# A change to a kernel

A Trainium2 kernel in raw Bass. Each change is traced through the code before it is run; then its result is given, and at the end why.

## The inputs

From the reference program:

~~~python
D_MODEL = 1024
BATCH = 1
SEQ = 512
DEPTH = 2
MEM_LEN = 256
Q_BLOCK = 128
NSA_Q_BLOCK = 32
N_BUCKETS = 32
MAX_DISTANCE = 128
RMS_EPS = 1e-6
ROPE_THETA = 10000.0
NEG_INF = -1e30
D_FF = 2816
A_HEADS = 8
A_KV = 2
A_GRP = A_HEADS // A_KV
A_DH = 64
CMP_LEN = 32
CMP_STRIDE = 16
SLC_LEN = 64
SLC_TOP = 16
WIN = 512
FORCE_BONUS = 1e3
B_HEADS = 8
B_DH = 64
IDX_HEADS = 8
IDX_DH = 32
IDX_TOPK_MAX = 256
C_HEADS = 8
C_Q_RANK = 256
C_KV_RANK = 128
C_DN = 64
C_DR = 32
C_DV = 64
D_HEADS = 4
D_DH = 64
D_DV = 128
X_HEADS = 4
X_DH = 128
N_BIAS_HEADS = A_HEADS + B_HEADS + D_HEADS
EV_SIZES = (A_HEADS * A_DH, 6 * A_KV * A_DH, 3 * A_HEADS,
            B_HEADS * B_DH, B_DH, B_DH, IDX_HEADS * IDX_DH, IDX_DH, IDX_HEADS)
EV_IN = sum(EV_SIZES)
EV_OUT = A_HEADS * A_DH + B_HEADS * B_DH
OD_SIZES = (C_Q_RANK, C_KV_RANK, C_DR, D_HEADS * 2 * D_DH, D_HEADS * 2 * D_DH, D_HEADS * D_DV)
OD_IN = sum(OD_SIZES)
OD_OUT = C_HEADS * C_DV + D_HEADS * D_DV
~~~

The reference program's inputs, by name, type and shape:

~~~text
x: float32 [1, 512, 1024]
mem: float32 [1, 256, 1024]
rel_bias_table: float32 [32, 20]
norm_pre: float32 [2, 4, 1024]
norm_post: float32 [2, 4, 1024]
mem_norm: float32 [2, 1024]
ffn_wg: float32 [2, 2, 1024, 2816]
ffn_wu: float32 [2, 2, 1024, 2816]
ffn_wd: float32 [2, 2, 2816, 1024]
ev_w_in: float32 [1, 1024, 2240]
ev_cmp_pe: float32 [1, 2, 32, 64]
ev_cmp_w: float32 [1, 2, 32, 64, 64]
ev_w_out: float32 [1, 1024, 1024]
od_w_in: float32 [1, 1024, 1952]
od_q_norm: float32 [1, 256]
od_kv_norm: float32 [1, 128]
od_w_uq: float32 [1, 256, 768]
od_w_ukv: float32 [1, 128, 1024]
od_lambda: float32 [1, 4, 64]
od_subln: float32 [1, 128]
od_w_out: float32 [1, 1024, 1024]
xa_wq: float32 [2, 1024, 512]
xa_wkv: float32 [2, 1024, 1024]
xa_wo: float32 [2, 512, 1024]
~~~

## The kernel

This version passes the check below. Parts that the changes do not touch are left out, as marked.

~~~python
import math
import numpy as np
import concourse.bass as bass
from concourse import mybir
F32, F32R, BF16, I32 = mybir.dt.float32, mybir.dt.float32r, mybir.dt.bfloat16, mybir.dt.int32
ACT, ALU, AXIS = mybir.ActivationFunctionType, mybir.AluOpType, mybir.AxisListType
P = 128
D, T, MEM, DFF, DEPTH = 1024, 512, 256, 2816, 2
KC = D // P
NT = T // P
MT = MEM // P
FC = DFF // P
BUCKETS, MAX_DIST = 32, 128
A_HEADS, B_HEADS, C_HEADS, D_HEADS, X_HEADS = 8, 8, 8, 4, 4
BIAS_HEADS = A_HEADS + B_HEADS + D_HEADS
DH, IDX_HEADS, IDX_DH, TOPK = 64, 8, 32, 128
# ... lines 17 to 19 left out
DN, DR, DV = 64, 32, 128
# ... lines 21 to 24 left out
LINE = T + P - 1
# ... lines 26 to 29 left out
HALF = (slice(0, T // 2), slice(T // 2, T))
# ... lines 31 to 35 left out
TAIL_POOL, TAIL_DVE = (1, 3, 5), (0, 2, 4, 6, 7)
N_LOGIT, N_PROB, N_PROBT = 3, 5, 3
IDX_RING = 4
# ... lines 39 to 46 stand in the diff
LAST_RSQRT = {(6, 0): 2, (6, 1): 2, (6, 2): 2, (7, 0): 4}
DOWN_TILES = (8, 7, 7)
EV_IN, OD_IN = 19, 16
IQ, IK, VG, KB, QB, KCMP, VCMP, KS, VS, KW, VW, QA = 0, 2, 3, 4, 5, 9, 10, 11, 12, 13, 14, 15
# ... lines 51 to 93 left out
def build(nc, a):
    UNIT, CHUNK, N_UNITS = plan()
# ... lines 96 to 98 left out
    class Region:
        def __init__(self, at):
            self.at = at
        def put(self, name, shape, dt):
            size = int(np.prod(shape[1:])) * (2 if dt == BF16 else 4)
            t = nc.alloc_sbuf_tensor_at(name, shape, dt, offset=self.at)
            self.at += -(-size // LINE_BYTES) * LINE_BYTES
            assert self.at <= nc.sbuf_usable_end, (name, self.at)
            return t
# ... lines 108 to 134 left out
    at_var = keep.at
# ... lines 136 to 138 left out
    gate = [m.put(f"gate{j}", [P, T], F32) for j in range(2)]
# ... lines 140 to 145 left out
    ev = m.put("ev_proj", [P, EV_IN, T], F32)
# ... lines 147 to 152 left out
    at = m.at
    ev_sets = m.put("ev_sets", [P, N_SETS, SET], F32)
    m.at = at + 9 * 4 * T
    vc_odd = m.put("v_cmp_odd", [P, P], F32)
    cmp_stat = m.put("cmp_stat", [P, 3, NT, 2], F32)
    m.at = at + 10 * 4 * T
    cmp_probT = m.put("cmp_probT", [P, NT * P // 2], F32)
    m.at = at + 11 * 4 * T
    n = Region(at)
    cmp_w = n.put("cmp_w", [P, 2, CMP_LEN // 2, DH], F32)
    cmp_x = n.put("cmp_x", [P, 2, CMP_LEN // 2, 2, N_CMP], F32)
    vcT = n.put("v_cmpT", [DH, 2, N_CMP], F32)
# ... lines 165 to 169 left out
    at = m.at
    n = Region(at + 6144)
# ... lines 172 to 180 stand in the diff
    dv = m.put("diff_v", [P, D_HEADS, NT, P], F32)
    od_bufs = attention_buffers(m, "od")
# ... lines 183 to 186 left out
    at = m.at
    od_strip = [m.put(f"od_strip{j}", [P, T], F32) for j in range(3)]
    n = Region(at)
# ... lines 190 to 192 left out
    at = m.at
    diff_o = m.put("diff_o", [P, D_HEADS, T], F32)
    diff_sq = m.put("diff_sq", [P, D_HEADS, T], F32)
    od_y = Region(at).put("od_y", [P, KC, T], F32)
    mla_sets = Region(at_od + (OD_IN + D_HEADS) * 4 * T).put("mla_sets", [P, N_SETS, SET], F32)
    n = Region(at_od)
# ... lines 199 to 201 left out
    m = Region(at_var)
# ... lines 203 to 219 left out
    lines_dram = nc.dram_tensor("bias_lines", [BIAS_HEADS, LINE + 1], F32, kind="Internal").ap()
    line_rows = nc.dram_tensor("bias_line_rows", [BIAS_HEADS, P, LINE + 1], F32, kind="Internal").ap()
    bank = [nc.alloc_psum_tensor(f"bank{b}", [P, 512], F32) for b in range(8)]
    B_STAT, B_RT = 4, 5
    B_T, B_O = (6, 7), (3, 4)
# ... lines 225 to 230 left out
    def bank_of(name, c, half=0):
        kind = name.rstrip("0123")
        if kind in ("up", "ev_in", "od_in") and c == R:
# ... lines 234 to 241 left out
        half, c = divmod(i, KC)
# ... lines 243 to 249 left out
    B_S = [(0, 1, 2, 5), (0, 1, 2, 5), (2, 5), (0, 1, 2), (0, 1, 2, 5)]
    sems = {}
    def sem(name):
        sems.setdefault(name, nc.alloc_semaphore(name))
        return sems[name]
# ... lines 255 to 259 left out
    chunk_out = sem("chunk_out")
# ... lines 261 to 283 left out
    krope_in = sem("krope_in")
    k_hi_done = sem("k_hi_done")
# ... lines 286 to 291 stand in the diff
    exp_done = sem("exp_done")
    probT_done = sem("probT_done")
# ... lines 294 to 297 left out
    idx_done = sem("idx_done")
    relu_done = sem("relu_done")
# ... lines 300 to 306 stand in the diff
    job_scaled = sem("job_scaled")
    bank_turned = sem("bank_turned")
    bank_copied = [sem(f"bank_copied{b}") for b in range(3)]
# ... lines 310 to 344 left out
    for kind, k in [("pre", 0), ("post", 1), ("pre", 1), ("mem", 0), ("post", 2), ("pre", 2), ("post", 3), ("pre", 3),
                    ("post", 4), ("pre", 4), ("post", 5), ("pre", 5), ("cq", 0), ("ckv", 0), ("sub", 0), ("mem", 1),
                    ("post", 6), ("pre", 6), ("post", 7), ("pre", 7), ("post", 8)]:
# ... lines 348 to 357 left out
    for kind, k in [("post", 1), ("mem", 0), ("post", 2), ("post", 3), ("post", 4), ("post", 5), ("mem", 1), ("post", 6),
                    ("post", 7), ("post", 8)]:
# ... lines 360 to 379 left out
    STRIPS = {0: (ev_heads, ev_strip, [sem(f"ev_strip_in{j}") for j in range(4)], 2),
              2: (list(range(A_HEADS + B_HEADS, BIAS_HEADS)), od_strip, [sem(f"od_strip_in{j}") for j in range(3)], 1)}
    EV_POS = {h: k for k, h in enumerate(ev_heads)}
    def kind_of(job):
        phase, (kind, h, i) = job
# ... lines 385 to 388 left out
        s.update(sums=None, opens=True, closes=True, turns=True)
        if kind.startswith("diff"):
            e = int(kind[-1])
            s.update(q=od[64 * e:64 * e + DH, DQ + h, q], k=od[64 * e:64 * e + DH, DK + h, 0:w], strip=h,
                     v=[dv[:, h, j, :] for j in range(i + 1)], parts=[(0, w, od_strip[h % 3][:, off:off + w], None)],
                     out=(h, slice(0, P), q), turns=e > 0, sums=diff_sum[:, 0, NT * h + i:NT * h + i + 1])
        else:
            s.update(q=xq[:, h, q], k=xkv[:, h, :], scale=-P ** -0.5, w=MEM, blocks=MT,
                     v=[xv[:, h, j, :] for j in range(MT)], parts=[(0, MEM, zero[:, 0:1].to_broadcast([P, MEM]), None)],
                     out=(h, slice(0, P), q), strip=None)
# ... lines 399 to 403 left out
    BUFS = [None, x_bufs, od_bufs, None, x_bufs]
    INFO = [[kind_of((p, job)) for job in jobs] for p, jobs in enumerate(JOBS)]
    n_turns = 0
    for infos in INFO:
        for n, info in enumerate(infos):
            info["turn"] = n_turns
            n_turns += info["turns"]
            after = infos[n + 1]["out"][0] if n + 1 < len(infos) else None
# ... lines 412 to 427 stand in the diff
            job.update(q=mla_q[0:DN + DR, h, tok], k=mla_k[0:DN + DR, h, 0:w],
                       v=[mla_v[:, j, DN * h:DN * h + DN] for j in range(i + 1)])
        job["bias"] = od_causal[:, off:off + w] if kind == "mla" else ev_strip[k % 4][:, off:off + w]
        return job
    GROUPS = {}
    n_bank = n_drain = n_exp = n_coef = n_scaled = n_turn_bank = n_out = n_cmp = 0
    n_copied = [0, 0, 0]
    for phase, names in attention_groups().items():
        GROUPS[phase] = []
        drained, n_quad = [0, 0, 0], 0
        for n, (kind, f, short) in enumerate(names):
            g = dict(kind=kind, f=f, short=short, opens=n == 0 or names[n - 1][1] != f,
                     ends=n + 1 == len(names) or names[n + 1][1] != f)
            g.update(bank0=n_bank, drain0=n_drain, exp0=n_exp, coef0=n_coef, scaled0=n_scaled, turn0=n_turn_bank,
                     out0=n_out, copied0=tuple(n_copied), drained=tuple(drained))
            if kind == "cmp":
                g.update(banks=[[]], n=n_cmp, strip=2 * f + 1)
                n_cmp, n_bank, n_drain, n_exp, n_turn_bank, n_out = (n_cmp + 1, n_bank + 1, n_drain + 1, n_exp + 1,
                                                                     n_turn_bank + 1, n_out + 1)
# ... lines 447 to 458 stand in the diff
                    n_copied[b] += 1
                g.update(set=(ev_sets if phase == 0 else mla_sets)[:, n_quad % N_SETS, :],
# ... lines 461 to 469 stand in the diff
    quad_stat = [t[:].rearrange("p j k -> p (j k)") for t in (neg_max, row_sum, coef)]
    cmp_max, cmp_sum, cmp_coef = (cmp_stat[:, k, :, :] for k in range(3))
    fill_of, fill_end, n_fill = [], {}, 8 * OD_FIRST
    for at_step, count in enumerate(OD_FILL):
        fill_of.append([divmod(n, KC) for n in range(n_fill, n_fill + count)])
# ... lines 475 to 484 left out
    def strip_group(phase, s, size):
        return max(info["strip"] // size for info in INFO[phase][:s + 1])
# ... lines 487 to 506 stand in the diff
            def load(j, src, cols):
                sp.dma_start(raw[j][:, 0:cols], src).then_inc(raw_loaded[j], 16)
# ... lines 509 to 565 left out
        def _(pool):
# ... lines 567 to 569 left out
            def split(j, cols, u, loaded, free):
# ... lines 571 to 576 left out
                pool.tensor_tensor(w_lo[j][:, 0:cols], raw[j][:, 0:cols], w_hi[j][:, 0:cols].bitcast(F32),
                                   ALU.subtract).then_inc(split_done, 1)
# ... lines 579 to 620 left out
            def projection(name, n, s):
# ... lines 622 to 625 left out
                elif s:
# ... lines 627 to 635 left out
            def q_parts(k0, k1):
                if k0 == 0:
# ... lines 638 to 656 stand in the diff
                    pool.wait_ge(chunk_out, CHUNK["ev_in"] + VCMP + 1)
                    pool.wait_ge(aux_in, AUX["ev"])
                kv, g, odd = n // 4, n // 2 % 2, n % 2
                e = slice(DH * g, DH * g + DH)
                proj = ev[e, (KCMP, VCMP)[kv], :]
                blocks = bass.AP(proj.tensor, proj.offset + odd,
                                 [list(proj.ap[0]), [2, CMP_LEN // 2], [CMP_STRIDE, N_CMP]])
# ... lines 664 to 681 stand in the diff
                    pool.wait_ge(group_coef, g["coef0"] + 1)
                    rate = gates[:, :, 3 * g["f"]:3 * g["f"] + 13:12]
# ... lines 684 to 687 left out
            def cmp_shift(s):
                g = GROUPS[0][s]
                pool.wait_ge(job_drained, g["drain0"] + 1)
                pool.tensor_tensor(cmp_prob[:], cmp_logit[:], cmp_max.unsqueeze(3).to_broadcast([P, NT, 2, GC]),
                                   ALU.subtract).then_inc(cmp_shifted, 1)
            def quad_attention(phase, hooks):
                groups = GROUPS[phase]
                for s in range(len(groups) + 1):
                    if s:
                        scale(phase, s - 1)
                    if s < len(groups) and groups[s]["kind"] == "cmp":
                        cmp_shift(s)
                        pool.wait_ge(cmp_shifted, groups[s]["n"] + 1)
                    if s in hooks:
                        if s and groups[s - 1]["kind"] == "cmp":
                            pool.wait_ge(cmp_scaled, groups[s - 1]["n"] + 1)
                        pool.wait_ge(job_drained, groups[s]["drain0"] + 1)
                        hooks[s]()
            def even_projection():
                for k in range(R):
                    straight(UNIT["ev_in"] + k)
                pre_norm_halves(1)
                for k in range(R, EV_IN):
                    straight(UNIT["ev_in"] + k)
                    if k >= EV_IN - 4:
                        pool.wait_ge(split_done, UNIT["ev_in"] + k + 1)
                        cmp_tokens(2 * (k - EV_IN + 4))
# ... lines 715 to 724 stand in the diff
            units(UNIT["ev_out"], KC, 2)
            for n in range(2):
                if n == 1:
# ... lines 728 to 734 left out
                    for k in range(4):
                        rows = slice(DR * k, DR * k + DR)
                        pool.tensor_tensor(mla_q[DN:DN + DR, k, :], rope_x[0][rows, :], rope_x[1][rows, :],
# ... lines 738 to 755 left out
        def _(pe):
# ... lines 757 to 949 left out
            def attention(phase, hooks={}):
# ... lines 951 to 953 left out
                def logit(s):
                    j, info = j0 + s, infos[s]
                    banks = B_S[phase]
                    if s >= len(banks):
                        pe.wait_ge(logit_done, j - len(banks) + 1)
                    if phase == 2 and s == 1:
                        pe.wait_ge(mla_ready, 3)
                    if phase in (1, 4) and (s < len(banks) or s % NT == 0):
                        name = f"xq{0 if phase == 1 else 1}"
                        last = max(s // NT, (banks[s] - CHUNK[name]) % R if s < 3 else 0)
                        pe.wait_ge(chunk_out, CHUNK[name] + last + 1)
# ... lines 965 to 982 left out
                def output(s):
# ... lines 984 to 987 left out
                    chunk, features, tokens = info["out"]
                    pe.wait_ge(probT_copied, t + 1)
                    if chunk >= 2 and tokens.start == 0:
                        if phase == 2:
                            pe.wait_ge(sub_sq, chunk - 1)
                        else:
                            pe.wait_ge(lo_done, SPLIT[OUT_KEY[phase]] + chunk - 1)
# ... lines 995 to 1008 left out
            def quad_attention(phase, hooks={}):
                groups = GROUPS[phase]
                def logits(s):
                    g = groups[s]
                    if g["kind"] == "cmp":
                        if s == 0:
                            pe.wait_ge(rows_done, V_ROWS["ev_v"] + 2 + 2)
                            pe.wait_ge(chunk_out, CHUNK["ev_in"] + EV_IN - 2)
                        else:
                            pe.wait_ge(job_drained, g["drained"][0])
                        for i in range(NT):
# ... lines 1020 to 1037 stand in the diff
                            pe.wait_ge(chunk_out, CHUNK["ukv"] + k + 1)
                        if phase == 3 and s == 1 and b == 0:
                            pe.wait_ge(q_nope, 4 + 4 + R)
                            pe.wait_ge(chunk_out, CHUNK["ukv"] + R)
# ... lines 1042 to 1062 stand in the diff
                        pe.wait_ge(rows_done, V_ROWS["ev_v"] + 2 + 7)
                    for b, jobs in enumerate(g["banks"]):
                        if g["copied0"][b]:
                            pe.wait_ge(bank_copied[b], g["copied0"][b])
                        out = bank[QB_TURN[b]]
                        if g["kind"] == "cmp":
# ... lines 1069 to 1072 left out
                        for job in jobs:
                            pe.wait_ge(job_scaled, g["scaled0"] + g["jobs"].index(job) + 1)
                            for k in range(job["i"] + 1):
                                to, frm = job["bank_cols"].start + P * k, job["cols"].start + P * k
                                mm = pe.transpose(out[:, to:to + P], g["set"][:, frm:frm + P], ident[:])
                        mm.then_inc(bank_turned, 1)
                def output(s):
                    g = groups[s]
# ... lines 1081 to 1085 left out
                    if g["kind"] == "cmp":
                        pe.wait_ge(bank_copied[0], g["copied0"][0] + 1)
                        for i in range(NT):
                            mm = pe.matmul(to[:, P * i:P * i + P], (vc, vc_odd)[i % 2][:],
                                           cmp_probT[:, P * (i // 2):P * (i // 2) + P], start=i == 0, stop=False,
                                           skip_group_check=True)
                        mm.then_inc(group_out, 1)
# ... lines 1093 to 1103 stand in the diff
                                frm = job["cols"].start + P * k
                                mm = pe.matmul(to[job["rows"], job["tok"]], job["v"][k], g["probT"][:, frm:frm + P],
                                               start=g["opens"] and at == 0 and k == 0,
                                               stop=g["ends"] and k == last, skip_group_check=True)
                                if at and k == last:
                                    mm.then_inc(group_out, 1)
                n = len(groups)
# ... lines 1111 to 1119 left out
            def out_projection(name, s, mem, heads, order):
# ... lines 1121 to 1124 left out
                for k, tile in enumerate(order):
# ... lines 1126 to 1150 left out
            def even_mixer(s):
# ... lines 1152 to 1162 left out
                def index_logits(n):
# ... lines 1164 to 1166 left out
                    for j in range(4):
                        e = slice(IDX_DH * j, IDX_DH * j + IDX_DH)
                        pe.matmul(bank[4 + j][:, 0:P * (i + 1)], ev[e, IQ + first // 4, P * i:P * i + P],
                                  ev[e, IK, 0:P * (i + 1)], start=True, stop=True).then_inc(idx_done, 1)
# ... lines 1171 to 1181 left out
                for k, src in enumerate((VS, VW)):
                    pe.wait_ge(chunk_out, c0 + src + 1)
                    turn_rows("ev_v", k, ev[:, src, :], NT)
                pe.wait_ge(aux_in, AUX["ev"])
                for kv in range(2):
                    pe.wait_ge(cmp_x_done, 4 * kv + 4)
# ... lines 1188 to 1233 left out
            def odd_mixer(s):
# ... lines 1235 to 1274 left out
                def value_rows(i):
                    tok = slice(P * i, P * i + P)
# ... lines 1277 to 1329 left out
        def _(act):
# ... lines 1331 to 1376 left out
            def first_half(s, name, y, c):
                src = bank[bank_of(name, c)][:, HALF[0]]
# ... lines 1379 to 1381 left out
            def last_square(s, name, c):
                src = bank[bank_of(name, c, 1)][:, HALF[1]]
# ... lines 1384 to 1399 left out
            def squares(s, name, y, n0=0, n1=KC):
                key = ("post", s)
                last_unit = UNIT[name] + LAST_UNITS[name.rstrip("0123")]
                for c in range(n0, n1):
                    src = y[:, c, :]
                    if c == KC - 1:
                        act.wait_ge(unit_done, last_unit)
                        src = bank[(CHUNK[name] + c) % R][:]
# ... lines 1408 to 1439 left out
            def copy_rows(key, k, dst, tiles, frm=None):
                n = TURN[key] + k
                act.wait_ge(turned, n + 1)
                src = bank[B_T[n % 2] if frm is None else frm][:, 0:P * tiles].rearrange("p (i t) -> p i t", i=tiles)
                act.activation(dst, src, ACT.Copy).then_inc(rows_done, 1)
            def load_strip(phase, k):
                heads, bufs, strip_in, _ = STRIPS[phase]
                src = bass.AP(line_rows.tensor, P * (LINE + 1) * heads[k] + P - 1, [[LINE, P], [1, T]])
# ... lines 1448 to 1451 left out
            def attention(phase, hooks={}, early={}):
                infos, j0 = INFO[phase], JOB0[phase]
                logits, _, probTs = BUFS[phase]
                if phase in STRIPS:
                    heads, bufs, _, size = STRIPS[phase]
# ... lines 1457 to 1483 left out
                def output_leaves(s):
                    f = infos[s]["out"][0]
                    act.wait_ge(pv_done, infos[s]["turn"] + 1)
                    src = bank[B_O[f % 2]]
# ... lines 1488 to 1490 left out
                    else:
                        act.activation(h_hi[:, f, :], src[:], ACT.Copy).then_inc(hi_done, 1)
# ... lines 1493 to 1503 left out
            def quad_attention(phase, hooks={}):
                groups = GROUPS[phase]
                def exp(s, n):
                    g = groups[s]
                    act.wait_ge(job_drained, g["drain0"] + n + 1)
# ... lines 1509 to 1515 left out
                def copy(s, b):
# ... lines 1517 to 1522 left out
                    else:
                        jobs = g["banks"][b]
                        to, w = g["probT"][:, jobs[0]["cols"].start:jobs[-1]["cols"].stop], jobs[-1]["bank_cols"].stop
                    act.activation(to, bank[QB_TURN[b]][:, 0:w], ACT.Copy).then_inc(bank_copied[b], 1)
# ... lines 1527 to 1531 left out
                def high(s):
                    g = groups[s]
                    act.wait_ge(group_out, g["out0"] + 2)
                    act.activation(h_hi[:, g["f"], :], bank[B_O[g["f"] % 2]][:], ACT.Copy).then_inc(hi_done, 1)
# ... lines 1536 to 1560 left out
            def memory(n, split_key):
# ... lines 1562 to 1564 left out
                for c in range(KC):
                    g = G_MEM + KC * n + c
                    act.activation(mem_hi[:, c, :], mem_sb[:, c, :], ACT.Copy, scale=gains[:, g:g + 1]).then_inc(hi_done, 1)
# ... lines 1568 to 1571 left out
            def memory_r(n):
                act.wait_ge(r_turned, SQ["mem", n]["rt"] + 1)
                act.activation(r_mem[:], bank[B_RT][:, 0:MEM], ACT.Copy).then_inc(r_copied, 1)
            def even_mixer(s):
# ... lines 1576 to 1583 left out
                act.activation(gates[:], ev_v[:, 2, :, DH:DH + 3 * A_HEADS], ACT.Exp, scale=-1.0).then_inc(gate_exp, 1)
                for k in range((NT - 1) * IDX_HEADS):
                    i = 1 + k // IDX_HEADS
                    act.wait_ge(idx_done, k + 1)
                    if k >= IDX_RING:
                        act.wait_ge(idx_added, k - IDX_RING + 1)
                    act.activation(relu[k % IDX_RING][:, 0:P * (i + 1)], bank[4 + k % 4][:, 0:P * (i + 1)],
# ... lines 1591 to 1607 stand in the diff
                act.wait_ge(cmp_done, 1)
                for g in range(2):
                    act.activation(kc[DH * g:DH * g + DH, GC * g:GC * g + N_CMP], bank[4][0:DH, N_CMP * g:N_CMP * g + N_CMP],
                                   ACT.Copy).then_inc(rows_done, 1)
                act.wait_ge(cmp_done, 2)
                act.activation(vcT[:], bank[5][0:DH, 0:2 * N_CMP], ACT.Copy).then_inc(rows_done, 1)
                act.wait_ge(cmp_done, 3)
                for g in range(2):
                    cols = slice(DH * g, DH * g + DH)
                    for at, to in ((GC * g, vc), (DH + GC * g, vc_odd)):
                        act.activation(to[at:at + N_CMP, cols], bank[4][0:N_CMP, P + DH * g:P + DH * g + DH],
                                       ACT.Copy).then_inc(rows_done, 1)
# ... lines 1620 to 1629 left out
            def odd_mixer(s):
# ... lines 1631 to 1639 left out
                for k in range(2):
                    act.wait_ge(mla_ready, k + 1)
                    act.activation(cq_hi[:, k, :], od[:, CQ + k, :], ACT.Copy).then_inc(hi_done, 1)
                copy_rows("dv", 0, dv[:, 0, :, :], NT)
                act.wait_ge(mla_ready, 3)
                act.activation(ckv_hi[:], od[:, CKV, :], ACT.Copy).then_inc(hi_done, 1)
# ... lines 1646 to 1654 left out
                for i in range(1, NT):
                    act.wait_ge(v_made, i)
                    act.activation(mla_v[:, i, :], bank[4 + i][:], ACT.Copy).then_inc(q_nope, 1)
                for k in range(4):
                    up_ready(act, 1, k)
                    src = bank[(b0 + k) % R]
                    act.activation(mla_q[0:DN, 2 * k + 1, :], src[DN:P, :], ACT.Copy).then_inc(chunk_out, 1)
                    act.activation(mla_q[0:DN, 2 * k, :], src[0:DN, :], ACT.Copy).then_inc(q_nope, 1)
                act.wait_ge(v_made, NT)
                act.activation(mla_v[:, 0, :], bank[4][:], ACT.Copy).then_inc(q_nope, 1)
                for k in range(4):
                    up_ready(act, 2, k)
                    act.activation(mla_k[0:DN, 2 * k, :], bank[(b0 + k) % R][0:DN, :], ACT.Copy).then_inc(q_nope, 1)
                def sub_high(h):
                    act.wait_ge(sub_normed, h + 1)
                    act.activation(h_hi[:, 4 + h, :], diff_o[:, h, :], ACT.Copy).then_inc(sub_hi, 1)
# ... lines 1671 to 1685 left out
            act.activation(lines[:, 0:512], bank[6][0:BIAS_HEADS, :], ACT.Copy).then_inc(rows_done, 1)
            act.activation(lines[:, 512:LINE + 1], bank[7][0:BIAS_HEADS, 0:LINE + 1 - 512], ACT.Copy).then_inc(rows_done, 1)
# ... lines 1688 to 1693 left out
            act.activation(ident_bf[:], ident[:], ACT.Copy).then_inc(lam_exp, 1)
            act.wait_ge(lines_out, 16)
            rows = bass.AP(lines_dram.tensor, 0, [[LINE + 1, BIAS_HEADS], [0, P], [1, LINE + 1]])
            act.dma_start(line_rows, rows).then_inc(lines_out, 16)
# ... lines 1698 to 1706 left out
        def _(dve):
# ... lines 1708 to 1832 left out
            def leave_pair(name, p):
                dve.wait_ge(unit_done, UNIT[name] + 2 * p + 2)
                src = bank[(CHUNK[name] + p) % R][:].rearrange("p (k t) -> p k t", k=2)
# ... lines 1836 to 1860 left out
            def ffn(s, f):
                u0, c0 = UNIT[f"up{f}"], CHUNK[f"up{f}"]
                def pair(i, first, p, gate_bank):
                    k, n = 4 * first + 2 * p, 2 * first + p
                    dve.wait_ge(unit_done, 4 * i + u0 + k + 1)
                    dve.tensor_tensor(gate[p][:], bank[gate_bank][:], r_sb[:], ALU.mult).then_inc(chunk_out, 1)
# ... lines 1867 to 1870 left out
                    dve.tensor_tensor(up[p][:], gate[p][:], up[p][:], ALU.mult).then_inc(prod_done, 1)
# ... lines 1872 to 1874 left out
                    dve.tensor_tensor(act_lo[:, 2 * i + n, :], up[p][:], act_hi[:, 2 * i + n, :].bitcast(F32),
                                      ALU.subtract).then_inc(act_done, 1)
# ... lines 1877 to 1884 left out
            def memory(n):
                key = ("mem", n)
                for c in range(KC):
                    g = G_MEM + KC * n + c
                    dve.wait_ge(hi_done, SPLIT[f"mem{n}"] + c + 1)
                    dve.scalar_tensor_tensor(mem_lo[:, c, :], mem_sb[:, c, :], gains[:, g:g + 1],
                                             mem_hi[:, c, :].bitcast(F32), ALU.mult, ALU.subtract).then_inc(lo_done, 1)
# ... lines 1892 to 1896 left out
            def attention(phase, hooks={}):
                infos, j0 = INFO[phase], JOB0[phase]
                logits = BUFS[phase][0]
                banks = B_S[phase]
                n, strips_seen = len(infos), [0]
                def logit(s):
                    j, info = j0 + s, infos[s]
                    if phase in STRIPS:
                        _, bufs, strip_in, _ = STRIPS[phase]
# ... lines 1906 to 1917 left out
                def invert(s):
# ... lines 1919 to 1922 left out
                    dve.reciprocal(coef[:, j % 8, 0:k],
                                   row_sum[:, j % 8, 0:k]).then_inc(coef_done, 1 if infos[s]["sums"] is None else 2)
# ... lines 1925 to 1939 left out
                def low(s):
                    f = infos[s]["out"][0]
                    dve.wait_ge(hi_done, SPLIT[OUT_KEY[phase]] + f + 1)
                    dve.tensor_tensor(h_lo[:, f, :], bank[B_O[f % 2]][:], h_hi[:, f, :].bitcast(F32),
                                      ALU.subtract).then_inc(lo_done, 1)
# ... lines 1945 to 1954 left out
            def quad_attention(phase, hooks={}):
                groups, strips_seen = GROUPS[phase], [0]
                def strips_in(last):
                    for k in range(strips_seen[0], last + 1):
                        dve.wait_ge(STRIPS[0][2][k % 4], 16 * (k // 4 + 1))
                        strips_seen[0] = k + 1
                def drain(s, b):
# ... lines 1962 to 1968 stand in the diff
                        dve.tensor_tensor_reduce(
                            out=g["set"][:, job["cols"]], in0=bank[QB_LOGIT[b]][:, job["bank_cols"]], in1=job["bias"],
                            scale=Q_SCALE[phase], scalar=3e38, op0=ALU.add, op1=ALU.min,
                            accum_out=quad_stat[0][:, slot:slot + 1]).then_inc(job_drained, 1)
# ... lines 1973 to 1979 stand in the diff
                            at = 2 * GC * i + GC * e
                            ins = dve.tensor_tensor_reduce(
                                out=cmp_logit[:, i, e, 0:n], in0=bank[QB_LOGIT[0]][:, at:at + n],
                                in1=ev_strip[(2 * g["f"] + e) % 4][:, off:off + CMP_STRIDE * (n - 1) + 1:CMP_STRIDE],
                                scale=Q_SCALE[0], scalar=3e38, op0=ALU.add, op1=ALU.min, accum_out=cmp_max[:, i, e:e + 1])
                    ins.then_inc(job_drained, 1)
                def invert(s):
                    g = groups[s]
                    if g["kind"] == "cmp":
# ... lines 1989 to 1993 left out
                    slots = slice(g["slot"], g["slot"] + 4)
                    dve.reciprocal(quad_stat[2][:, slots], quad_stat[1][:, slots]).then_inc(group_coef, 1)
                def scale(s):
                    g = groups[s]
                    if g["kind"] == "cmp":
# ... lines 1999 to 2005 left out
                            ins = dve.tensor_scalar(out, out, r, job["gate"], ALU.mult, ALU.mult)
                        ins.then_inc(job_scaled, 1)
                def low(s):
                    f = groups[s]["f"]
                    dve.wait_ge(hi_done, SPLIT[OUT_KEY[phase]] + f + 1)
                    dve.tensor_tensor(h_lo[:, f, :], bank[B_O[f % 2]][:], h_hi[:, f, :].bitcast(F32),
                                      ALU.subtract).then_inc(lo_done, 1)
# ... lines 2013 to 2030 left out
            def even_mixer(s):
# ... lines 2032 to 2047 left out
                dve.wait_ge(aux_in, AUX["ev"])
# ... lines 2049 to 2096 left out
            def odd_mixer(s):
# ... lines 2098 to 2102 left out
                for key, d, cs, g0, lo in ((("cq", 0), 2 * P, (CQ, CQ + 1), G_Q, (cq_lo[:, 0, :], cq_lo[:, 1, :])),
# ... lines 2104 to 2110 left out
                    for k, c in enumerate(cs):
                        hi = cq_hi[:, k, :] if key[0] == "cq" else ckv_hi[:]
# ... lines 2113 to 2129 left out
                for k in range(4):
                    rows = slice(DR * k, DR * k + DR)
# ... lines 2132 to 2195 left out
    half = DR // 2
# ... lines 2197 to 2214 left out
def kernel(x, mem, rel_bias_table, norm_pre, norm_post, mem_norm, ffn_wg, ffn_wu, ffn_wd,
# ... lines 2216 to 2232 left out
    sizes = (A_HEADS * DH, 12 * DH, 3 * A_HEADS, B_HEADS * DH, DH, DH, IDX_HEADS * IDX_DH, IDX_DH, IDX_HEADS)
    at = np.cumsum((0,) + sizes)
    qa, kva, ga, qb, kb, vb, iq, ik, iw = (w[:, at[n]:at[n + 1]] for n in range(9))
    pair = [qa[:, DH * h:DH * h + DH] for c in range(4) for h in (c, c + 4)]
# ... lines 2237 to 2239 left out
    rows = [w[DH * h:DH * h + DH] for c in range(4) for h in (c, c + 4)] + [w[A_HEADS * DH:]]
# ... lines 2241 to 2269 left out
~~~

## The check

Each version is built for the chip and then run in the instruction-level simulator with its race detector on. The run must end, and the outputs must be finite and agree with the reference within bounds. A version can fail by a data race, a semaphore race, a deadlock, NaN or inf, wrong values, a read of memory that it has not written, or a refusal by the build. The simulator fills memory that was never written with NaN and refuses most reads of bytes that still belong to an earlier tile.

## Change 1, to the kernel above

~~~diff
--- before.py
+++ after.py
@@ -39,8 +39,10 @@
 SCALE_AT, TURN_AT, OUT_AT = 3, 4, 6
 Q_TURN, Q_OUT, Q_LEAVE = 2, 3, 4
 QB_LOGIT, QB_TURN = (0, 1, 2), (5, 6, 7)
-N_SETS, SET, Q_RING = 3, 2 * (NT + 1) * P, 8
-EV_Q = {1: 2, 2: 3, 3: 4, 4: 5, 6: 6, 7: 7, 8: 8, 9: 9, 11: 10, 12: 11, 17: 12, 18: 13, 20: 14, 21: 15}
+N_SETS, SET, Q_RING = 3, 2 * (NT + 1) * P, 4
+TILED = (((0, 0), (3, 0), (3, 1), (3, 2), (1, 0), (0, 1), (1, 1), (0, 2), (1, 2), (2, 0), (2, 1), (2, 2)),
+         ((0, 0), (3, 0), (3, 1), (0, 1), (3, 2), (1, 0), (0, 2), (1, 1), (2, 0), (2, 1), (1, 2), (2, 2)))
+EV_Q = {2: 1, 6: 2, 8: 3, 11: 4, 12: 5, 17: 6, 20: 7}
 EV_W = {13: (0, 0), 14: (0, 1), 16: (0, 2), 19: (1, 0), 22: (1, 1), 23: (1, 2)}
 OD_W = {1: (0, 0), 2: (0, 1), 3: (0, 2), 4: (1, 0), 5: (1, 1), 6: (1, 2)}
 SECOND_RSQRT = {(4, 1): 1, (4, 2): 1, (5, 0): 1, (5, 1): 1, (5, 2): 2, (6, 0): 1, (6, 1): 1, (6, 2): 2}
@@ -172,9 +174,11 @@
     relu = [n.put(f"relu{j}", [P, T], F32) for j in range(IDX_RING)]
     score = [ev[:, VG, :], sq[0][:], sq_sum[:]]
     ev_y = Region(at).put("ev_y", [P, KC, T], F32)
-    k_st = [[Region(at + 4096 * n + 2048 * p).put(f"k_st{n}_{p}", [P, T], F32R) for p in range(2)] for n in range(4)]
-    k_st.append([Region(at_var + 2048 * c).put(f"k_st4_{c}", [P, T], F32R) for c in (KCMP, VCMP)])
-    q_st = [Region(at_var + 2048 * j).put(f"q_st{j}", [P, T], F32R) for j in (0, 1, 2, 3, KS, VS, KW, VW)]
+    k_parts = [[Region(at + 4096 * n + 2048 * p).put(f"k_{n}_{p}", [P, T], F32R) for p in range(2)] for n in range(2)]
+    k_parts.append([Region(at_var + 2048 * c).put(f"k_2_{p}", [P, T], F32R) for p, c in enumerate((KCMP, VCMP))])
+    q_slots = (0, 1), (2, 3), (KS, VS), (KW, VW)
+    q_parts_of = [[Region(at_var + 2048 * c).put(f"q_{j}_{p}", [P, T], F32R) for p, c in enumerate(q_slots[j])]
+                  for j in range(Q_RING)]
     m = Region(at_var)
     at_od = m.at
     od = m.put("od_proj", [P, OD_IN, T], F32)
@@ -286,6 +290,7 @@
     k_lo_pool = sem("k_lo_pool")
     q_hi_done = sem("q_hi_done")
     q_lo_done = sem("q_lo_done")
+    short_done = sem("short_done")
     cmp_x_done = sem("cmp_x_done")
     qk_done = sem("qk_done")
     logit_done = sem("logit_done")
@@ -300,7 +305,7 @@
     idx_added = sem("idx_added")
     cmp_zero = sem("cmp_zero")
     cmp_done = sem("cmp_done")
-    bank_logits = sem("bank_logits")
+    bank_logits = [sem(f"bank_logits{b}") for b in range(3)]
     job_drained = sem("job_drained")
     job_exp = sem("job_exp")
     group_coef = sem("group_coef")
@@ -412,16 +417,17 @@
             info["ends"] = after != info["out"][0]
     def quad_job(kind, f, e, i):
         w, off, tok = P * (i + 1), T - P - P * i, slice(P * i, P * i + P)
-        job = dict(i=i, w=w, tok=tok, rows=slice(DH * e, DH * e + DH), mask=None, k_lo=None, strip=None, gate=None)
+        job = dict(i=i, w=w, tok=tok, rows=slice(DH * e, DH * e + DH), mask=None, strip=None, gate=None)
         if kind in ("slc", "win"):
             b, h, k = ("slc", "win").index(kind), f + 4 * e, 2 * f + e
-            n = 2 * b + e
-            job.update(q=q_st[k % Q_RING][:, tok], k=k_st[n][0][:, 0:w], k_lo=k_st[n][1][:, 0:w], strip=k,
+            job.update(q=[t[job["rows"], tok] for t in q_parts_of[f % Q_RING]],
+                       k=[t[job["rows"], 0:w] for t in k_parts[b]], strip=k,
                        v=[ev_v[:, b, j, DH * e:DH * e + DH] for j in range(i + 1)],
                        gate=gates[:, i, 3 * h + b + 1:3 * h + b + 2])
         elif kind == "dsa":
             k = A_HEADS + 2 * (f - 4) + e
-            job.update(q=q_st[k % Q_RING][:, tok], k=k_st[4][0][:, 0:w], k_lo=k_st[4][1][:, 0:w], strip=k,
+            job.update(q=[t[job["rows"], tok] for t in q_parts_of[f % Q_RING]],
+                       k=[t[job["rows"], 0:w] for t in k_parts[2]], strip=k,
                        v=[ev_v[:, 2, j, 0:DH] for j in range(i + 1)], mask=taken_mask[:, i - 1, 0:w] if i else None)
         else:
             h = 2 * f + e
@@ -447,12 +453,14 @@
                 n_copied[0] += 1
                 drained[0] = n_drain
             else:
-                g["jobs"] = [quad_job(kind, f, e, i) for i in (short, NT - 1 - short) for e in range(2)]
+                sizes = (short, NT - 1 - short) if kind == "mla" else (NT - 1 - short, short)
+                g["jobs"] = [quad_job(kind, f, e, i) for i in sizes for e in range(2)]
                 at = 0
                 for job in g["jobs"]:
                     job["cols"] = slice(at, at + job["w"])
                     at += job["w"]
-                g["banks"] = [g["jobs"][0:2], g["jobs"][2:3], g["jobs"][3:4]]
+                cuts = (0, 2, 3, 4) if kind == "mla" else (0, 1, 2, 4)
+                g["banks"] = [g["jobs"][cuts[b]:cuts[b + 1]] for b in range(3)]
                 for b, jobs in enumerate(g["banks"]):
                     for k, job in enumerate(jobs):
                         job["bank_cols"] = slice(k * job["w"], (k + 1) * job["w"])
@@ -461,9 +469,10 @@
                          probT=probT_sets[:, n_quad % 2, :], slot=4 * (n_quad % 4),
                          strip=max(job["strip"] or 0 for job in g["jobs"]))
                 n_quad += 1
+                g["tiled"] = n_quad
                 n_bank, n_turn_bank = n_bank + 3, n_turn_bank + 3
                 n_drain, n_exp, n_scaled, n_out = n_drain + 4, n_exp + 4, n_scaled + 4, n_out + 2
-                drained = [n_drain - 2, n_drain - 1, n_drain]
+                drained = [n_drain - 4 + cut for cut in cuts[1:]]
             n_coef += 1
             GROUPS[phase].append(g)
     Q_SCALE = {0: -DH ** -0.5, 3: -(DN + DR) ** -0.5}
@@ -487,20 +496,13 @@
     def first_of(phase, s, size):
         group = strip_group(phase, s, size)
         return group if s == 0 or strip_group(phase, s - 1, size) < group else None
-    def q_chunk(g):
-        return QA + g // 2 if g < A_HEADS else QB + (g - A_HEADS) // 2
+    def q_chunk(f):
+        return QA + f if f < A_HEADS // 2 else QB + f - A_HEADS // 2
     def up_ready(engine, unit, k):
         if k < 3:
             engine.wait_ge(mla_chunk, 3 * unit + k + 1)
         else:
             engine.wait_ge(unit_done, UNIT["uq"] + unit + 1)
-    def k_rows(n):
-        e = DH * (n % 2)
-        return ev[e:e + DH, (KS, KW)[n // 2], :]
-    def q_head(g):
-        chunk, e = q_chunk(g), DH * (g % 2)
-        other = DH - e
-        return ev[e:e + DH, chunk, :], q_st[g % Q_RING][e:e + DH, :], q_st[g % Q_RING][other:other + DH, :]
     with nc.Block() as block:
         @block.sync
         def _(sp):
@@ -638,19 +640,19 @@
                     pool.wait_ge(relu_done, (NT - 1) * IDX_HEADS)
                     pool.wait_ge(rows_done, V_ROWS["vg"] + 1)
                 for k in range(k0, k1):
-                    src, hi, lo = q_head(k)
-                    if k == 3:
+                    src, (hi, lo) = ev[:, q_chunk(k), :], q_parts_of[k % Q_RING]
+                    if k == 1:
                         pool.wait_ge(mask_done, 1)
-                    if k == 4:
+                    if k == 2:
                         pool.wait_ge(rows_done, V_ROWS["ev_v"] + 2)
                     if k >= Q_RING:
-                        last = max(n for n, g in enumerate(GROUPS[0]) if g["kind"] != "cmp" and k - Q_RING in
-                                   [job["strip"] for job in g["jobs"]])
-                        pool.wait_ge(bank_logits, GROUPS[0][last]["bank0"] + 3)
+                        last = max(n for n, g in enumerate(GROUPS[0]) if g["kind"] != "cmp" and g["f"] == k - Q_RING)
+                        for b in range(3):
+                            pool.wait_ge(bank_logits[b], GROUPS[0][last]["copied0"][b] + 1)
                     pool.wait_ge(chunk_out, CHUNK["ev_in"] + q_chunk(k) + 1)
-                    pool.tensor_scalar(hi, src, 1.0, 0.0, ALU.mult, ALU.add).then_inc(q_hi_done, 1)
+                    pool.tensor_scalar(hi[:], src, 1.0, 0.0, ALU.mult, ALU.add).then_inc(q_hi_done, 1)
                     pool.wait_ge(q_hi_done, k + 1)
-                    pool.tensor_tensor(lo, src, hi.bitcast(F32), ALU.subtract).then_inc(q_lo_done, 1)
+                    pool.tensor_tensor(lo[:], src, hi[:].bitcast(F32), ALU.subtract).then_inc(q_lo_done, 1)
                     pool.wait_ge(q_lo_done, k + 1)
             def cmp_tokens(n):
                 if n == 0:
@@ -664,18 +666,11 @@
                 pe_ = cmp_pe[e, kv, odd:CMP_LEN:2].unsqueeze(2).to_broadcast([DH, CMP_LEN // 2, N_CMP])
                 pool.tensor_tensor(cmp_x[DH * odd:DH * odd + DH, kv, :, g, :], blocks, pe_, ALU.add).then_inc(cmp_x_done, 1)
                 pool.wait_ge(cmp_x_done, n + 1)
-            def k_low(n0, n1):
-                for n in range(n0, n1):
-                    pool.wait_ge(k_hi_done, 2 * n + 2)
-                    e = slice(DH * (n % 2), DH * (n % 2) + DH)
-                    for half in range(2):
-                        pool.tensor_tensor(k_st[n][1][DH * half:DH * half + DH, :], k_rows(n),
-                                           k_st[n][0][e, :].bitcast(F32), ALU.subtract).then_inc(k_lo_pool, 1)
-                        pool.wait_ge(k_lo_pool, 2 * n + half + 1)
-            def kb_low():
-                pool.wait_ge(k_hi_done, 9)
-                pool.tensor_tensor(k_st[4][1][:], ev[:, KB, :], k_st[4][0][:].bitcast(F32), ALU.subtract).then_inc(k_lo_pool, 1)
-                pool.wait_ge(k_lo_pool, 9)
+            def k_low(n):
+                hi, lo = k_parts[n]
+                pool.wait_ge(k_hi_done, n + 1)
+                pool.tensor_tensor(lo[:], ev[:, (KS, KW, KB)[n], :], hi[:].bitcast(F32), ALU.subtract).then_inc(k_lo_pool, 1)
+                pool.wait_ge(k_lo_pool, n + 1)
             def scale(phase, s):
                 g = GROUPS[phase][s]
                 if g["kind"] == "cmp":
@@ -715,10 +710,10 @@
                         cmp_tokens(2 * (k - EV_IN + 4) + 1)
             ffn(0, 0)
             even_projection()
-            k_low(0, 2)
-            q_parts(0, 2)
-            k_low(2, 4)
-            kb_low()
+            k_low(0)
+            q_parts(0, 1)
+            k_low(1)
+            k_low(2)
             hooks = {s: lambda k=k: q_parts(k, k + 1) for s, k in EV_Q.items()}
             hooks.update({s: lambda k=k, part=part: split_part(UNIT["ev_out"] + k, part) for s, (k, part) in EV_W.items()})
             quad_attention(0, hooks)
@@ -1020,18 +1015,18 @@
                             mm = pe.matmul(bank[QB_LOGIT[0]][:, 2 * GC * i:2 * GC * i + 2 * GC],
                                            ev[:, QA + g["f"], P * i:P * i + P], kc[:], start=i == 0, stop=i == NT - 1,
                                            skip_group_check=True)
-                        mm.then_inc(bank_logits, 1)
+                        mm.then_inc(bank_logits[0], 1)
                         return
                     if phase == 0 and g["short"] == 0:
-                        pe.wait_ge(q_lo_done, g["strip"] + 1)
+                        pe.wait_ge(q_lo_done, g["f"] + 1)
                         if g["f"] in (0, 4):
-                            pe.wait_ge(k_lo_pool, {"slc": 4, "win": 8, "dsa": 9}[g["kind"]])
+                            pe.wait_ge(k_lo_pool, {"slc": 1, "win": 2, "dsa": 3}[g["kind"]])
                     if g["kind"] == "dsa" and g["f"] == 4:
                         pe.wait_ge(mask_done, NT - 1)
-                    masked = []
+                    if phase == 0:
+                        tiled_logits(s)
+                        return
                     for b, jobs in enumerate(g["banks"]):
-                        if phase == 0 and s == 1 and b:
-                            pe.wait_ge(chunk_out, CHUNK["ev_in"] + EV_IN - 2 + b)
                         if phase == 3 and s == 0:
                             k = (QB_LOGIT[b] - CHUNK["ukv"]) % R
                             pe.wait_ge(q_nope, 4 + 4 + k + 1)
@@ -1042,21 +1037,33 @@
                         if g["drained"][b]:
                             pe.wait_ge(job_drained, g["drained"][b])
                         for n, job in enumerate(jobs):
-                            out = bank[QB_LOGIT[b]][:, job["bank_cols"]]
-                            mm = pe.matmul(out, job["q"], job["k"], start=n == 0, stop=job["k_lo"] is None,
-                                           skip_group_check=True)
-                            if job["k_lo"] is not None:
-                                mm = pe.matmul(out, job["q"], job["k_lo"], start=False, stop=job["mask"] is None,
-                                               skip_group_check=True)
-                        if jobs[0]["mask"] is None and not masked:
-                            mm.then_inc(bank_logits, 1)
-                        else:
-                            masked.append((b, jobs))
-                    for b, jobs in masked:
-                        for job in jobs:
+                            mm = pe.matmul(bank[QB_LOGIT[b]][:, job["bank_cols"]], job["q"], job["k"], start=n == 0,
+                                           stop=True, skip_group_check=True)
+                        mm.then_inc(bank_logits[b], 1)
+                def tiled_logits(s):
+                    g = groups[s]
+                    if s == 1:
+                        pe.wait_ge(chunk_out, CHUNK["ev_in"] + EV_IN)
+                    if s:
+                        pe.wait_ge(job_drained, max(g["drained"]))
+                    home = {n: b for b, jobs in enumerate(g["banks"]) for n in range(4) if g["jobs"][n] in jobs}
+                    masked = [b for b, jobs in enumerate(g["banks"]) if jobs[0]["mask"] is not None]
+                    for n, term in TILED[g["short"]]:
+                        job, b = g["jobs"][n], home[n]
+                        if (n, term) == (2, 0):
+                            pe.wait_ge(short_done, g["tiled"])
+                        mm = pe.matmul(bank[QB_LOGIT[b]][:, job["bank_cols"]], job["q"][term == 2], job["k"][term == 1],
+                                       start=term == 0 and n != 2, stop=term == 2 and b not in masked,
+                                       skip_group_check=True)
+                        if (n, term) == (3, 2):
+                            mm.then_inc(short_done, 1)
+                        elif term == 2 and b not in masked:
+                            mm.then_inc(bank_logits[b], 1)
+                    for b in masked:
+                        for job in g["banks"][b]:
                             mm = pe.matmul(bank[QB_LOGIT[b]][:, job["bank_cols"]], ident_bf[:], job["mask"], start=False,
                                            stop=True, skip_group_check=True)
-                        mm.then_inc(bank_logits, 1)
+                        mm.then_inc(bank_logits[b], 1)
                 def turn(s):
                     g = groups[s]
                     if phase == 0 and s == 0:
@@ -1093,11 +1100,8 @@
                         return
                     for at in (0, 2):
                         pair = g["jobs"][at:at + 2]
-                        if at == 0:
-                            pe.wait_ge(bank_copied[0], g["copied0"][0] + 1)
-                        else:
-                            pe.wait_ge(bank_copied[1], g["copied0"][1] + 1)
-                            pe.wait_ge(bank_copied[2], g["copied0"][2] + 1)
+                        for b in [b for b, jobs in enumerate(g["banks"]) if any(job in jobs for job in pair)]:
+                            pe.wait_ge(bank_copied[b], g["copied0"][b] + 1)
                         last = pair[0]["i"]
                         for k in range(last + 1):
                             for job in pair:
@@ -1591,17 +1595,14 @@
                                    ACT.Relu).then_inc(relu_done, 1)
                 c0 = CHUNK["ev_in"]
                 def k_high(n):
-                    for half in range(2):
-                        act.activation(k_st[n][0][DH * half:DH * half + DH, :], k_rows(n), ACT.Copy).then_inc(k_hi_done, 1)
+                    act.activation(k_parts[n][0][:], ev[:, (KS, KW, KB)[n], :], ACT.Copy).then_inc(k_hi_done, 1)
                 act.wait_ge(chunk_out, c0 + KS + 1)
                 k_high(0)
                 act.wait_ge(idx_added, (NT - 1) * IDX_HEADS)
+                act.wait_ge(chunk_out, c0 + KW + 1)
                 k_high(1)
-                act.wait_ge(chunk_out, c0 + KW + 1)
+                act.wait_ge(cmp_x_done, 8)
                 k_high(2)
-                k_high(3)
-                act.wait_ge(cmp_x_done, 8)
-                act.activation(k_st[4][0][:], ev[:, KB, :], ACT.Copy).then_inc(k_hi_done, 1)
                 for b in range(2):
                     copy_rows("ev_v", b, ev_v[:, b, :, :], NT)
                 act.wait_ge(cmp_zero, 4)
@@ -1962,7 +1963,7 @@
                     g = groups[s]
                     if phase == 0:
                         strips_in(g["strip"])
-                    dve.wait_ge(bank_logits, g["bank0"] + b + 1)
+                    dve.wait_ge(bank_logits[b], g["copied0"][b] + 1)
                     for job in g["banks"][b]:
                         n = g["jobs"].index(job)
                         slot = g["slot"] + n
@@ -1973,7 +1974,7 @@
                 def cmp_drain(s):
                     g = groups[s]
                     strips_in(g["strip"])
-                    dve.wait_ge(bank_logits, g["bank0"] + 1)
+                    dve.wait_ge(bank_logits[0], g["copied0"][0] + 1)
                     for i in range(NT):
                         n, off = 8 * i + 7, T - P - P * i + CMP_LEN - 1
                         for e in range(2):
~~~

### Trace

1. Hunks in the diff's order.
   - Constants: `Q_RING` goes from 8 to 4, `TILED` is new, and `EV_Q` has one entry per chunk f from 1 to 7.
   - Buffers: `k_parts[0..1]` at `at`..`at+8192`, `k_parts[2]` in chunks 9 and 10. `q_parts_of` holds (0,1), (2,3), (11,12), (13,14).
   - Semaphores: `short_done` is new, and `bank_logits` becomes three.
   - `quad_job` takes q and k as hi/lo lists on rows 64e..64e+63.
   - Groups: phase 0 puts the long jobs first with cuts (0,1,2,4). `tiled` is new and `drained` is recomputed.
   - Helpers are removed. Pool's `q_parts` and `k_low`, PE's `logits`, `tiled_logits` and `output`, ACT's `k_high`, and the DVE waits are rewritten.

2. Group tables. In phase 0 with short=0, the jobs are n=0 (i=3, e=0, w=512), n=1 (i=3, e=1, w=512), n=2 (i=0, e=0, w=128) and n=3 (i=0, e=1, w=128).
   - Bank 0 holds job 0, bank 1 holds job 1, and bank 2 holds jobs 2 and 3 at columns 0:128 and 128:256.
   - With short=1 the widths are 384, 384 and 256+256. No bank exceeds 512 fp32 columns, and the group sums to 1280 = `SET`.
   - `mla` keeps cuts (0,2,3,4). Its `drained` is n-2, n-1, n, as before. Phase 0 gives n-3, n-2, n, which matches drains of 1, 1 and 2 jobs.

3. `home` uses `g["jobs"][n] in jobs`, which compares dictionaries. Could it reach an AP comparison? The keys start `i, w, tok, rows`. Jobs of one size differ at `rows`, and the others differ at `i`. The comparison therefore stops before `q`, and the same object matches by identity. `home` = {0:0, 1:1, 2:2, 3:2}.

4. Row tiles. e=0 jobs read partitions 0..63 and e=1 jobs read 64..127, so matmuls of the two can run together. The Trainium skill (PSUM page) says that two TensorE writes from different row tiles into one bank collide. Which banks receive both?
   - Only bank 2 does: job 3 (high rows) and job 2 (low rows). Both `TILED` rows place (3,0),(3,1),(3,2) ahead of (2,0).
   - (3,2) carries `mm.then_inc(short_done, 1)`, and (2,0) is preceded by `pe.wait_ge(short_done, g["tiled"])`.
   - `tiled` is 1 for the first quad group, 2 for the next, and so on. `cmp` neither raises `n_quad` nor increments `short_done`. Only phase 0 enters this path, so the counts agree. A semaphore on the matmul itself is a completion signal.
   - Meanwhile job 0 fills bank 0 and job 1 fills bank 1. In the second row, (1,2) falls between (2,1) and (2,2), in a different bank.

5. Accumulation flags in bank 2. (3,0) has `start=True` and clears the whole bank's bits. (2,0) has start False because `n != 2` is false. Its columns are disjoint from job 3's, so it finds clear bits and overwrites. (2,1) and (2,2) then add. Banks 0 and 1 each start at term 0, and both rows list terms in the order 0, 1, 2.

6. Arithmetic. Term 0 is q_hi·k_hi, term 1 uses `job["k"][1]` (lo), and term 2 uses `job["q"][1]`. These are the three products the stacked form gave. For `dsa`, the old code multiplied hi and lo on opposite halves against the full `KB` chunk, so both halves of that chunk carry the same key and rows 64e are correct. For `slc` and `win`, h = f+4e matches the weight pairing `for h in (c, c + 4)`.

7. Masked groups. For `dsa` short=0, banks 0 and 1 are masked, and bank 2 (i=0) is not.
   - (2,2) increments `bank_logits[2]`; the mask loop increments [0] and [1].
   - For short=1 all three increments come from the mask loop, each once after its bank's jobs.
   - The mask matmuls contract over all 128 rows, so they share array rows with the tile that wrote the bank before. They use the whole array, so no separate neighbouring row tile is left to run beside them. That hazard does not appear in the printed lines, though the page gives no measurement of this mixture.

8. `bank_logits` counts. `copied0[b]` counts earlier uses of bank b. `cmp` raises only [0], and its matmul increments only `bank_logits[0]`. A quad group raises all three. DVE waits for `copied0[b] + 1`.
   - Assuming the order implied by the hooks (cmp, then four quads, per f): group 0 takes [0] to 1. Group 1 waits for 2, 1, 1. Group 5 (cmp) waits for 6 on [0].
   - The counts continue into phase 3 because `n_copied` is not reset.

9. Bank reuse. `tiled_logits` waits `max(g["drained"])`. After `cmp`, `drained[0]` is the newest count, so the maximum covers everything. The first quad group replaced waits up to `EV_IN - 2 + 2` with `EV_IN`, the same final value. Can waiting for all drains before bank 0 deadlock? The old code reached the same last count within the same `logits(s)`, but after a quad group only before bank 2, so there the matmuls of banks 0 and 1 now lie behind the wait too; as long as DVE drains the whole of one group before the next, none of the drains waited for needs them.

10. Pool `q_parts`. k=0 writes chunks 0 and 1 (IQ) after `relu_done`, at its full count, and the vg rows. The index matmuls have finished reading by then.
    - k=1 writes chunks 2 and 3. IK is covered by the same wait, and the VG score buffer by `mask_done` 1, the value formerly required for chunk 3.
    - k=2 writes KS and VS after `rows_done` for both value turns. KS was read by ACT (`k_hi_done`) and by Pool itself (`k_lo_pool`).
    - k=3 writes KW and VW. The rows wait at k=2 covers VW, and `k_low(1)` covers KW.
    - PE waits `q_lo_done >= f+1`, and each `q_parts` trip increments it once.

11. Ring reuse. k=4 (hook 11) waits for all three banks of f=0's last quad group. Bank 0 covers job 0 and bank 1 covers job 1. Bank 2 covers job 2, and job 3 before it through `short_done`, so all four readers are done. For k=7 (hook 20), f=3's last group is already drained in that order. f=1 is supplied at hook 2, before its first quad group, and f=2 at hook 6. No cycle appears. No `EV_Q` key collides with an `EV_W` key.

12. K parts. ACT writes `k_parts[0][0]` at the old `k_st0_0` address. `k_parts[1]` overlies the index region from `at+6144`, but `k_high(1)` comes after `idx_added`. It also waits for KW. `k_high(2)` waits `cmp_x_done` 8 before overwriting KCMP, and VCMP is written later by Pool. KB was produced before KW in `chunk_out` order. Pool waits 1, 2, 3, and PE requires 1, 2, 3.

13. `output`. Phase 0 pair 0 waits for copies of banks 0 and 1, and pair 2 for bank 2. `mla` gets bank 0, then banks 1 and 2. For f>=4, opening with i=3, k=0 clears each output half. The later i=0 columns find clear bits and overwrite. Two `group_out` increments still come at the end of each quad group, in phase 0 after the long jobs.

14. Operands: Pool reads and writes SBUF only, q and k keep F32R, and each pair starts on the same partition. Hidden users of `bank_logits` or the old names cannot be judged. The strip-reload lines and the `probT` reuse wait are also left out.

15. No printed line yields a fault. The riskiest new access is job 2 entering bank 2 from the low row tile behind job 3 from the high one. `pe.wait_ge(short_done, g["tiled"])` closes it, and the clear bits left by (3,0) make its first write correct. The forecast is a pass, with the remaining doubt on unseen waits and on mixing tile modes.

Verdict before the run: it passes the check (chance of passing: 77 in 100).

### Result

The version passed the check. It also gave the right result on a Trainium2 chip.

## Why change 1 passed

A near version failed with a data race:

~~~text
PsumBankConflict: PSUM bank conflict (core 0): DVE READ(bank0) and the earlier PE WRITE(bank0) both use PSUM bank 0, partitions 0-31, and nothing orders them: the earlier instruction is PE instruction #2318 and engine DVE is only synchronized with PE instructions through #2310.
Prior Instruction I-4699 :  PE Matmult out=[dt.float32@bank0_set:[[512, 128], [1, 512]]] in=[dt.float32r@k_0_0_115_set:[[512, 64], [1, 512]], dt.float32r@q_0_1_122_set+384:[[512, 64], [1, 128]]] start_tensor_calc=False stop_tensor_calc=True tile_size=(64, 128) tile_position=(0, 0)  update:S[bank_logits0]++1
[cut]
~~~

From that version to this one:

~~~diff
--- before.py
+++ after.py
@@ -1045,6 +1045,6 @@
                     if s == 1:
                         pe.wait_ge(chunk_out, CHUNK["ev_in"] + EV_IN)
-                    if g["drained"][2]:
-                        pe.wait_ge(job_drained, g["drained"][2])
+                    if s:
+                        pe.wait_ge(job_drained, max(g["drained"]))
                     home = {n: b for b, jobs in enumerate(g["banks"]) for n in range(4) if g["jobs"][n] in jobs}
                     masked = [b for b, jobs in enumerate(g["banks"]) if jobs[0]["mask"] is not None]
~~~

The tightest place is the first quad group after a `cmp` group. `cmp` uses only bank 0, so only `drained[0]` moves: group 1 carries `drained` = (1, 0, 0). The near version tested `g["drained"][2]`, which is 0, so it issued no wait. `pe.wait_ge(job_drained, max(g["drained"]))` waits for 1, the single increment that ends `cmp_drain`.

The message fits. Its matmul has k_0_0, q_0_1 at +384, 512 columns and tile position (0, 0), with an update of bank_logits0. That is job 0, term 2 of the first slc group, eighth in `TILED[0]`. 2318 − 2310 = 8, so #2310 is likely the last `cmp` matmul, and the DVE read is likely `cmp_drain`, which had waited only for `bank_logits[0]` to reach 1.

Later `cmp` groups leave the same gap: at group 6 `drained` is (18, 15, 17) in the order the trace assumes, so index 2 would again miss the `cmp` drain (not run).

The kernel before the change was safe through `pe.wait_ge(job_drained, g["drained"][b])`, taken per bank. The deciding rule comes from the message and the PSUM page: PE and DVE must not use one bank and quadrant unordered.

The trace in hindsight. The forecast was right, and step 9 decided it: "After `cmp`, `drained[0]` is the newest count, so the maximum covers everything." The last step ranked the `short_done` order as riskiest, while the near run broke at the wait of step 9.

Step 6 is false: "the three products the stacked form gave". The old `k_lo` lay on both halves against stacked hi and lo, so the old form gave four products. This version drops lo·lo, a small term, and the outputs stay within bounds.

Step 8 assumed the group order. Step 6 on the `KB` halves, and step 14, rested partly on left-out lines. The simulator pass settles the hidden users of old names for the build. The chip run gave the right result with the mixed tile modes of step 7.

To carry over. When per-bank waits are merged into one, check that the merged count is the newest over all banks, in particular after a group that uses only one bank and advances only that bank's entry.
